# A change to a kernel

A Trainium2 kernel in Tile. Each change is traced through the code before it is run; then its result is given, and at the end why.

## The inputs

From the reference program:

~~~python
D_MODEL = 1024
BATCH = 1
SEQ = 256
DEPTH = 2
MIX_WIDTH = D_MODEL
SGU_CHUNK = 128
SGU_WIDTH = MIX_WIDTH // 2
SGU_GROUPS = 4
SGU_GROUP_DIM = SGU_WIDTH // SGU_GROUPS
ATT_WIDTH = MIX_WIDTH - SGU_WIDTH
ATT_HEAD_DIM = 64
ATT_HEADS = ATT_WIDTH // ATT_HEAD_DIM
IDX_HEADS = 4
IDX_HEAD_DIM = 64
TOPK_MAX = 256
ROPE_THETA = 500000.0
ROPE_FRACTION = 4
D_FF = 2816
Q_BLOCK = 128
RMS_EPS = 1e-6
N_MOD = 9
OFF_SGU_U = 0
OFF_SGU_V = OFF_SGU_U + SGU_WIDTH
OFF_Q = OFF_SGU_V + SGU_WIDTH
OFF_K = OFF_Q + ATT_WIDTH
OFF_V = OFF_K + ATT_WIDTH
OFF_IQ = OFF_V + ATT_WIDTH
OFF_IK = OFF_IQ + IDX_HEADS * IDX_HEAD_DIM
OFF_IW = OFF_IK + IDX_HEAD_DIM
PROJ_WIDTH = OFF_IW + IDX_HEADS
GRID_W = 64
CTX_LEN = 256
N_MIXERS = 2
N_ATTN_LAYERS = (DEPTH + N_MIXERS - 1) // N_MIXERS
N_LRU_LAYERS = DEPTH // N_MIXERS
HEAD_DIM = 64
N_HEADS = D_MODEL // HEAD_DIM
N_KV_HEADS = 4
GQA_GROUP = N_HEADS // N_KV_HEADS
WINDOW = 128
BLOCK = 128
ROPE_BASE = 10000.0
D_RNN = 1280
CONV_W = 4
def setup_inputs(seed=0):
    out = dict(first_inputs(seed))
    for name, value in second_inputs(seed + 1).items():
        if name != "x":
            out[name + "_2"] = value
    return out
def setup_inputs(seed=0):
    import zlib
    import numpy as np
    out = dict(_drawn_inputs(seed))
    spreads = {}
    factors = {'ada_b': 3.473,
     'norm_ffn1': 8.0,
     'norm_mix': 5.043,
     'sgu_b': 8.0,
     'norm_ffn2': 8.0,
     'final_norm': 8.068,
     'attn_sink_2': 64.0,
     'lru_conv_b_2': 18.49,
     'lru_b_a_2': 200.0,
     'lru_b_i_2': 200.0,
     'ada_b_2': 6.196,
     'norm_g_2': 3.566,
     'lru_w_a_2': 6.678,
     'lru_w_i_2': 3.135}
    for name, (base, spread) in spreads.items():
        noise = np.random.default_rng([zlib.crc32(name.encode()), seed]).standard_normal(out[name].shape)
        drawn = base * np.exp(spread * noise) if base else spread * noise
        out[name] = __import__('jax').numpy.asarray(drawn.astype(out[name].dtype))
    for name, factor in factors.items():
        out[name] = (out[name] * factor).astype(out[name].dtype)
    return out
~~~

## The kernel

This version passes the check below. Parts that the changes do not touch are left out, as marked.

~~~python
from contextlib import ExitStack
import numpy as np
import concourse.bass as bass
import concourse.tile as tile
from concourse import mybir
from concourse._compat import with_exitstack
F = mybir.dt.float32
FR = mybir.dt.float32r
I32 = mybir.dt.int32
AF = mybir.ActivationFunctionType
OP = mybir.AluOpType
AX = mybir.AxisListType
D = 1024
S = 256
KT = D // 128
DFF = 2816
DFF2 = 4096
DRNN = 1280
# ... lines 19 to 22 left out
C_ID, C_LOW, C_UP, C_INV, C_ROPE = 0, 128, 256, 384, 392
C_W = 648
def constants():
# ... lines 26 to 30 left out
    inv = (10000.0 ** (-np.arange(0, 32, 2) / 32)).astype(np.float32)
    n = np.arange(S)
    ar = (n // 64).astype(np.float32)[:, None] * inv
    ac = (n % 64).astype(np.float32)[:, None] * inv
# ... lines 35 to 37 left out
    sin = (np.sin(ang) * sign).reshape(2, 128, 64).transpose(1, 0, 2)
    c[:, C_ROPE:C_ROPE + 128] = cos.reshape(128, 128)
    c[:, C_ROPE + 128:] = sin.reshape(128, 128)
    c[:, C_INV:C_INV + 8] = (500000.0 ** (-np.arange(0, 16, 2) / 16)).astype(np.float32)
    return c
class Step:
# ... lines 44 to 51 stand in the diff
    n = int(np.prod(dims))
    v = t[:, :n]
    if len(dims) == 1:
        return v
    if len(dims) == 2:
# ... lines 57 to 63 stand in the diff
        pool = lambda name, bufs, **k: ctx.enter_context(tc.tile_pool(name=name, bufs=bufs, **k))
        self.p_const = pool("const", 1)
        self.p_raw = pool("raw", self.RAW)
        self.p_hi = pool("whi", self.HI)
        self.p_lo = pool("wlo", self.HI)
        self.p_g = pool("g", 26)
        self.p_h = pool("h", 12)
        self.p_sm = pool("sm", 6)
        self.p_ps = pool("ps", 8, space=bass.MemoryType.PSUM)
        self.uid = 0
        self.steps = []
# ... lines 75 to 77 left out
    def const(self, n, name, dt=F):
        return self.p_const.tile([128, n], dt, name=name, tag=name)
    def g(self, dt=F):
        return self.p_g.tile([128, 1024], dt, name=self.name("g"), tag="g")
    def h(self, dt=F):
        return self.p_h.tile([128, 512], dt, name=self.name("h"), tag="h")
    def sm(self):
        return self.p_sm.tile([128, 32], F, name=self.name("s"), tag="s")
    def ps(self):
        return self.p_ps.tile([128, 512], F, name=self.name("ps"), tag="ps")
    def st(self, out, fn, chunks=(), pe=0.0, needs=(), gives=(), glue=False):
        out.append(Step(fn, list(chunks), pe, list(needs), list(gives), glue))
    def load(self, ch):
        nc = self.nc
        if ch.pre is not None:
            ch.pre()
        ch.raw = self.p_raw.tile([128, 1024], F, name=self.name("raw"), tag="raw")
        v = shaped(ch.raw, ch.dims)
# ... lines 96 to 102 stand in the diff
        lo = self.p_lo.tile([128, 1024], FR, name=self.name("wl"), tag="wl")
        n = ch.n
        nc.scalar.copy(out=hi[:, :n], in_=ch.raw[:, :n])
        nc.vector.tensor_tensor(out=lo[:, :n], in0=ch.raw[:, :n], in1=hi[:, :n].bitcast(F), op=OP.subtract)
        ch.hi, ch.lo = shaped(hi, ch.dims), shaped(lo, ch.dims)
# ... lines 108 to 138 stand in the diff
            return main
        total = sum(s.pe for s in main) or 1.0
        out, j, t = [], 0, 0.0
        for s in main:
            out.append(s)
            t += s.pe
            while j < len(aux) and (j + 1) * total <= t * len(aux) * 1.0001:
                out.append(aux[j])
# ... lines 147 to 149 left out
    def merge(main, fill, plan):
# ... lines 151 to 153 left out
        tm, tf = sum(s.pe for s in main), sum(s.pe for s in fill) or 1.0
# ... lines 155 to 157 left out
        while i < len(main) or j < len(fill):
            rm = ready(main[i]) if i < len(main) else float("inf")
            rf = ready(fill[j]) if j < len(fill) else float("inf")
            if i < len(main) and main[i].pe == 0 and rm < float("inf"):
                take = main
            elif j < len(fill) and fill[j].pe == 0 and rf < float("inf"):
                take = fill
            elif i < len(main) and main[i].glue:
                take = main
            elif j < len(fill) and fill[j].glue:
                take = fill
            elif rm <= t and not (rf <= t and df / tf < plan(dm / tm)):
                take = main
            elif rf <= t or rf < rm:
                take = fill
            else:
                take = main
            if take is main:
                s, r, i = main[i], rm, i + 1
# ... lines 177 to 180 left out
            assert r < float("inf"), (s.needs, i, j)
# ... lines 182 to 188 left out
            out.append(s)
        return out
    def put_split(self, hi, lo, src):
        self.nc.scalar.copy(out=hi, in_=src)
        self.nc.vector.tensor_tensor(out=lo, in0=src, in1=hi.bitcast(F), op=OP.subtract)
    def rstd(self, ss, n=1):
        nc = self.nc
        r = self.sm()
        nc.vector.tensor_scalar(out=r[:, :n], in0=ss, scalar1=1.0 / D, scalar2=EPS, op0=OP.mult, op1=OP.add)
        nc.gpsimd.tensor_tensor(out=r[:, 8:8 + n], in0=r[:, :n], in1=self.mhalf[:, :n], op=OP.pow)
        return r[:, 8:8 + n]
    def mm3(self, out, wh, wl, xh, xl, first, last):
        mm = self.nc.tensor.matmul
        mm(out, wh, xh, start=first, stop=False)
        mm(out, wh, xl, start=False, stop=False)
        mm(out, wl, xh, start=False, stop=last)
    def setup(self):
# ... lines 206 to 225 stand in the diff
        nc.vector.memset(one[:, :128], 1.0)
        self.ones = self.const(128, "ones", FR)
        nc.vector.tensor_copy(out=self.ones, in_=one[:, :128])
        self.ccol = self.const(24, "ccol")
# ... lines 230 to 236 stand in the diff
        nc.vector.tensor_copy(out=pf[:, :2], in_=pos)
# ... lines 238 to 244 stand in the diff
        c2 = float(np.float32(np.floor((two_pi - c1) * 2 ** 21) / 2 ** 21))
        c3 = float(np.float32(two_pi - c1 - c2))
        for out, quarter in ((self.rsin, 0.0), (self.rcos, 0.25)):
            k, r = self.sm(), self.sm()
            kk, rr = k[:, :16], r[:, :16]
            nc.vector.tensor_scalar(out=kk, in0=an[:, :16], scalar1=float(1.0 / two_pi), scalar2=quarter,
                                    op0=OP.mult, op1=OP.add)
            nc.vector.tensor_scalar(out=kk, in0=kk, scalar1=magic, scalar2=None, op0=OP.add)
            nc.vector.tensor_scalar(out=kk, in0=kk, scalar1=magic, scalar2=None, op0=OP.subtract)
            src = an[:, :16]
            for cpart in (c1, c2, c3):
                nc.vector.scalar_tensor_tensor(out=rr, in0=kk, scalar=-cpart, in1=src, op0=OP.mult, op1=OP.add)
                src = rr
            if quarter:
                nc.vector.tensor_scalar(out=rr, in0=rr, scalar1=float(np.pi / 2), scalar2=None, op0=OP.add)
# ... lines 260 to 273 stand in the diff
        nc.tensor.transpose(p[:, :110], rows[:110, :128], self.ident[:110, :110])
        nc.vector.tensor_copy(out=self.lv, in_=p[:, :110])
        lam = self.lv[:, 90:110]
        a, e, y, q = self.sm()[:, :20], self.sm()[:, :20], self.sm()[:, :20], self.sm()[:, :20]
        nc.vector.tensor_scalar(out=a, in0=lam, scalar1=-1.0, scalar2=None, op0=OP.mult)
        nc.vector.tensor_tensor(out=e, in0=lam, in1=a, op=OP.min)
        nc.scalar.activation(out=e, in_=e, func=AF.Exp)
        nc.vector.tensor_scalar(out=y, in0=e, scalar1=2.0, scalar2=None, op0=OP.add)
# ... lines 282 to 285 left out
        for n in range(17, 0, -2):
            nc.vector.tensor_tensor(out=q, in0=q, in1=e, op=OP.mult)
            nc.vector.tensor_scalar(out=q, in0=q, scalar1=2.0 / n, scalar2=None, op0=OP.add)
        nc.vector.tensor_tensor(out=q, in0=q, in1=y, op=OP.mult)
        nc.vector.scalar_tensor_tensor(out=q, in0=a, scalar=0.0, in1=q, op0=OP.max, op1=OP.add)
# ... lines 291 to 299 stand in the diff
        return g
    def ada(self, w, b, j, c0, kind, dst, gain=None):
        nc, out = self.nc, []
        st = {}
        col = slice(j * D, (j + 1) * D)
        def pre():
            st["acc"] = self.g()
# ... lines 307 to 318 stand in the diff
            if gain is not None:
                st["gain"] = self.bcast_row(gain)
        self.st(out, parts, gives=[((id(dst), 0), 3.0)])
        def fin():
            hi, lo = st["hi"], st["lo"]
            d = self.g()
            for c in range(2):
                p = self.ps()
                cs = slice(c * 512, (c + 1) * 512)
                nc.tensor.matmul(p, self.ones, hi[:, cs], start=True, stop=False)
                nc.tensor.matmul(p, self.ones, lo[:, cs], start=False, stop=True)
                if kind == "scale":
                    nc.vector.scalar_tensor_tensor(out=d[:, cs], in0=p, scalar=1.0, in1=st["gain"][:, cs],
                                                   op0=OP.add, op1=OP.mult)
                elif kind == "gate":
                    nc.vector.tensor_tensor(out=d[:, cs], in0=p, in1=st["gain"][:, cs], op=OP.mult)
                else:
                    nc.scalar.activation(out=d[:, cs], in_=p, func=AF.Copy, scale=0.5 if kind == "half" else 1.0)
            dst[0] = d
            st.clear()
        self.st(out, fin, pe=0.9, needs=[(id(dst), 0)], gives=[((id(dst), 1), 1.5)])
        return out
    def adas(self, *vectors):
        out, late = [], None
        for v in vectors:
            v = list(v)
            fin = v.pop()
            if late is not None:
                v.insert(2, late)
            late = fin
            out += v
        return out + [late]
    def norm(self, x, A, SH, hT, e, vec_events=False):
        nc = self.nc
        chains, trs = [], []
        for tt in range(2):
            st = {}
            def chain(tt=tt, st=st):
# ... lines 357 to 360 left out
                nc.vector.tensor_tensor(out=h, in0=h, in1=SH[0], op=OP.add)
# ... lines 362 to 364 left out
            def tr(tt=tt, st=st):
                if tt == 0:
                    hT[:] = [self.g(FR).rearrange("p (k t) -> p k t", k=4) for _ in range(4)]
                h = st.pop("h")
                for half in range(2):
                    p = self.blocks_T(h[:, half * 512:(half + 1) * 512], 4)
                    ts = slice(tt * 128, (tt + 1) * 128)
# ... lines 372 to 374 left out
            self.st(trs, tr, pe=1.0, needs=[(e, "h", tt)], gives=[((e, "T", tt), 2.2)])
        return chains + trs
    def in_mm(self, p, m, chunks, hT):
        for k in range(KT):
            ch, kk = chunks[k // 4], k % 4
            cs = slice(m * 128, (m + 1) * 128)
            self.mm3(p[:, m], ch.hi[:, kk, cs], ch.lo[:, kk, cs], hT[k // 4][:, kk], hT[2 + k // 4][:, kk],
                     k == 0, k == KT - 1)
    def in_pair(self, out, w, c0, hT, done, needs=(), gives=()):
        ch = [Chunk([(None, w[h * 512:(h + 1) * 512, c0:c0 + 256].rearrange("(k p) c -> p k c", p=128))], (4, 256))
              for h in range(2)]
        st = {}
        def a():
            st["p"] = self.ps().rearrange("p (m t) -> p m t", m=2)
            self.in_mm(st["p"], 0, ch, hT)
        def b():
            self.in_mm(st["p"], 1, ch, hT)
            for c in ch:
                c.hi = c.lo = None
            done(st.pop("p"))
        self.st(out, a, ch, 2.65, needs=needs)
        self.st(out, b, [], 2.65, gives=gives, glue=True)
# ... lines 397 to 399 left out
    def tok_chunks(self, out, w, r0, nk, c0, n, src, done, needs=(), gives=()):
        st = {}
        for q in range(nk // 2):
            rows = slice(r0 + q * 256, r0 + (q + 1) * 256)
            ch = Chunk([(None, w[rows, c0:c0 + n].rearrange("(k p) c -> p k c", p=128))], (2, n))
            def fn(q=q, ch=ch):
                if q == 0:
                    st["p"] = [self.ps(), self.ps()]
                mm = self.nc.tensor.matmul
                for kk in range(2):
                    k = q * 2 + kk
                    xh, xl = src(k)
                    for tt in range(2):
                        ts = slice(tt * 128, (tt + 1) * 128)
                        o = st["p"][tt][:, :n]
                        mm(o, xh[:, ts], ch.hi[:, kk], start=k == 0, stop=False)
                        mm(o, xh[:, ts], ch.lo[:, kk], start=False, stop=False)
                        mm(o, xl[:, ts], ch.hi[:, kk], start=False, stop=k == nk - 1)
                ch.hi = ch.lo = None
                if q == nk // 2 - 1:
                    done(st.pop("p"))
            self.st(out, fn, [ch], 2.65 * n / 512, needs=needs if q == 0 else (), gives=gives if q == nk // 2 - 1 else ())
    def out_mm(self, acc, ch, ah, al, tt, first, last):
        mm = self.nc.tensor.matmul
        ts = slice(tt * 128, (tt + 1) * 128)
        for c in range(2):
            cs = slice(c * 512, (c + 1) * 512)
            o = acc[2 * tt + c]
            mm(o, ah[:, ts], ch.hi[:, cs], start=first, stop=False)
            mm(o, ah[:, ts], ch.lo[:, cs], start=False, stop=False)
        for c in range(2):
            cs = slice(c * 512, (c + 1) * 512)
            mm(acc[2 * tt + c], al[:, ts], ch.hi[:, cs], start=False, stop=last)
    def out_steps(self, w, order, act, e, finish, gives, tail=4):
        per, acc = [], []
        nk = len(order)
        chs = {k: Chunk([(None, w[k * 128:(k + 1) * 128, :])], (D,)) for k in order}
        def use(k, tts):
            if k == order[0] and 0 in tts:
                acc[:] = [self.ps() for _ in range(4)]
            for tt in tts:
                self.out_mm(acc, chs[k], act[k][0], act[k][1], tt, k == order[0], k == order[-1])
                if k == order[-1]:
                    finish(acc, tt)
            if 1 in tts:
                chs[k].hi = chs[k].lo = act[k] = None
        for k in order[:nk - tail]:
            out = []
            self.st(out, lambda k=k: use(k, (0, 1)), [chs[k]], 2.65, needs=[(e, "a", k)])
            per.append(out)
        last = []
        for tt in range(2):
            for k in order[nk - tail:]:
                self.st(last, lambda tt=tt, k=k: use(k, (tt,)), [chs[k]] if tt == 0 else [], 1.32,
                        needs=[(e, "a", k)], gives=[gives(tt)] if k == order[-1] else (), glue=tt + k > order[nk - tail])
        return per, last
    def add_gated(self, x, y, tt, G):
        nc = self.nc
        for c in range(2):
            cs = slice(c * 512, (c + 1) * 512)
            u = self.h()
            nc.vector.tensor_tensor(out=u, in0=y[c], in1=G[0][:, cs], op=OP.mult)
            nc.vector.tensor_tensor(out=x[:, tt, cs], in0=x[:, tt, cs], in1=u, op=OP.add)
    def add_normed(self, x, y, tt, G):
# ... lines 464 to 468 left out
        nc.vector.tensor_tensor(out=ss[:, 2:3], in0=ss[:, 0:1], in1=ss[:, 1:2], op=OP.add)
        r = self.rstd(ss[:, 2:3])
        for c in range(2):
            cs = slice(c * 512, (c + 1) * 512)
            u = self.h()
            nc.vector.scalar_tensor_tensor(out=u, in0=y[c], scalar=r, in1=G[0][:, cs], op0=OP.mult, op1=OP.mult)
            nc.vector.tensor_tensor(out=x[:, tt, cs], in0=x[:, tt, cs], in1=u, op=OP.add)
# ... lines 476 to 485 left out
        out, st = [], {}
# ... lines 487 to 520 left out
    def ctx_out(self, out, w, r0, nk, act, y, first, needs, gives):
        nc = self.nc
        def done(c):
            def fn(p):
                cs = slice(c * 512, (c + 1) * 512)
                if first and c == 0:
                    y[:] = [self.g(), self.g()]
                for tt in range(2):
                    if first:
                        nc.scalar.copy(out=y[tt][:, cs], in_=p[tt])
                    else:
                        nc.vector.tensor_tensor(out=y[tt][:, cs], in0=y[tt][:, cs], in1=p[tt], op=OP.add)
                if c == 1:
                    act[:] = [None] * nk
# ... lines 535 to 569 left out
    def mix(self, l, hT, e, finish, gives):
        nc, t = self.nc, self.t
        w = t["mix_w_in"][l]
        out, st = [], {}
        Q0, K0, V0, I0 = 1024, 1536, 2048, 2560
        tsl = [slice(0, 128), slice(128, 256)]
        def prep_sgu():
            raw = self.h().rearrange("p (g s) -> p g s", g=4)
# ... lines 578 to 722 left out
        def pv(m):
            o = self.ps()
            for j in range(3):
                for a in range(2):
                    rows = slice(a * 64, a * 64 + 64)
# ... lines 728 to 735 left out
                st["at"] = self.act_tile()
# ... lines 737 to 765 left out
        E = lambda *k: (e,) + k
        self.tok_chunks(out, w, 0, KT, I0, 324, ht, got_i, needs=hn, gives=[(E("i"), 4.5)])
        self.tok_chunks(out, w, 0, KT, K0, 512, ht, got_qk("k"), gives=[(E("kt"), 5.5)])
        self.st(out, prep_i)
        self.st(out, idx_T, pe=0.7, needs=[E("i")], gives=[(E("iT"), 1.5)])
# ... lines 771 to 775 left out
        self.st(out, k_T, pe=0.9, needs=[E("kt")])
        self.tok_chunks(out, w, 0, KT, V0, 512, ht, got_v)
        self.st(out, q_T, pe=0.9, needs=[E("qt")], gives=[(E("qT"), 1.2)])
        self.st(out, lambda: topk(0), gives=[(E("k0"), 6.0)])
        self.st(out, prep_sgu, gives=[(E("sw"), 4.0)])
        self.tok_chunks(out, w, 0, KT, 512, 512, ht, got_va)
        self.st(out, lambda: scores(1), pe=3.5, needs=[E("k1"), E("qT")], gives=[(E("P1"), 10.0)])
        self.in_pair(out, w, 0, hT, got_u(0), gives=[(E("u0"), 0.8)])
        self.st(out, lambda: scores(0), pe=1.8, needs=[E("k0")], gives=[(E("P0"), 8.0)])
        self.in_pair(out, w, 256, hT, got_u(1), gives=[(E("u1"), 0.8)])
        self.st(out, hT.clear)
        self.st(out, sgu_T, pe=0.5, needs=[E("sw")], gives=[(E("swT"), 1.0)])
# ... lines 788 to 811 left out
    def attn(self, hT, is_x, kv, e, finish, gives, y=None):
        nc, t = self.nc, self.t
        w = t["attn_w_qkv_2"][0]
        out, st = [], {}
        tsl = [slice(0, 128), slice(128, 256)]
        def got_kv(p):
            ks = []
            for _ in range(2):
# ... lines 820 to 822 left out
                ks.append(k)
            v = self.h().rearrange("p (t c) -> p t c", t=2)
            st["kd"] = []
            for tt in range(2):
# ... lines 827 to 829 left out
                if is_x:
# ... lines 831 to 834 left out
                st["kd"].append(kd)
            kv.append((ks, v))
# ... lines 837 to 844 left out
        def got_q(c):
            def got(p):
                st[f"qt{c}"] = []
                for tt in range(2):
                    q = self.h().rearrange("p (n k) -> p n k", k=64)
                    src = p[tt].rearrange("p (n k) -> p n k", k=64)
                    if is_x:
# ... lines 852 to 854 left out
                    st[f"qt{c}"].append(q)
            return got
        def q_T(c):
            q = self.g().rearrange("p (m t) -> p m t", m=4)
            for tt in range(2):
                p = self.blocks_T(st[f"qt{c}"][tt].rearrange("p n k -> p (n k)"), 4).rearrange("p (m t) -> p m t", m=4)
                nc.scalar.activation(out=q[:, :, tsl[tt]], in_=p, func=AF.Copy, scale=0.125)
            st[f"qt{c}"] = None
            st[f"q{c}"] = q
        def scores(j, tt):
            src = kv[::-1] if is_x else kv
# ... lines 866 to 869 left out
            for b in range(4 // per):
                p = self.ps().rearrange("p (h k) -> p h k", k=n)
                for i in range(per):
# ... lines 873 to 875 left out
                    for s, (ks, _) in enumerate(src):
                        nc.tensor.matmul(p[:, i, s * 256:(s + 1) * 256], q, ks[j // 2][:, j % 2, a],
                                         start=True, stop=True)
                if is_x:
                    o = p[:, 0, (1 - tt) * 128:(2 - tt) * 128]
                    nc.vector.tensor_tensor(out=o, in0=o, in1=self.up if tt else self.low, op=OP.add)
                nc.vector.tensor_reduce(out=mx[:, b * per:(b + 1) * per], in_=p, axis=AX.X, op=OP.max)
                banks.append(p)
            sk = self.sink[:, 4 * j:4 * j + 4]
            nc.vector.tensor_tensor(out=mx[:, 0:4], in0=mx[:, 0:4], in1=sk, op=OP.max)
            nc.vector.tensor_scalar(out=mx[:, 4:8], in0=mx[:, 0:4], scalar1=-1.0, scalar2=None, op0=OP.mult)
            nc.vector.tensor_tensor(out=mx[:, 8:12], in0=sk, in1=mx[:, 4:8], op=OP.add)
            nc.scalar.activation(out=mx[:, 8:12], in_=mx[:, 8:12], func=AF.Exp)
            P = []
            for i in range(4):
                if i % per == 0:
                    P.append(self.h().rearrange("p (h k) -> p h k", k=n))
                nc.scalar.activation(out=P[-1][:, i % per], in_=banks[i // per][:, i % per], func=AF.Exp,
                                     bias=mx[:, 4 + i:5 + i], accum_out=mx[:, 12 + i:13 + i])
            nc.vector.tensor_tensor(out=mx[:, 12:16], in0=mx[:, 12:16], in1=mx[:, 8:12], op=OP.add)
# ... lines 896 to 900 left out
        def p_T(j, tt):
            nk = 4 if is_x else 2
            if tt == 0:
                st[f"PT{j}"] = [(self.g() if is_x else self.h()).rearrange("p (k t) -> p k t", t=256) for _ in range(4)]
# ... lines 905 to 913 left out
        def pv(j):
            src = kv[::-1] if is_x else kv
            nk = 2 * len(src)
            ah, al = self.act_tile()
            for mm_ in range(2):
                o = self.ps()
# ... lines 920 to 927 left out
        def prep():
            tab = self.h()[:, :256]
            nc.sync.dma_start(out=tab, in_=t["cst"][:, C_ROPE:])
            st["rope"] = tab.rearrange("p (f t k) -> p f t k", f=2, t=2)
        if is_x:
# ... lines 933 to 935 left out
        E = lambda *k: (e,) + k
        z = 1.0 if is_x else 0.5
        self.tok_chunks(out, w, 0, KT, 1024, 512, ht, got_kv, needs=[E("T", 0), E("T", 1)], gives=[(E("kt"), 5.0)])
        self.tok_chunks(out, w, 0, KT, 0, 512, ht, got_q(0), gives=[(E("q0"), 5.0)])
        self.st(out, k_T, pe=0.9, needs=[E("kt")])
        self.tok_chunks(out, w, 0, KT, 512, 512, ht, got_q(1), gives=[(E("q1"), 5.0)])
        self.st(out, lambda: q_T(0), pe=0.9, needs=[E("q0")], gives=[(E("qT0"), 1.5)])
        self.st(out, hT.clear)
        self.st(out, lambda: q_T(1), pe=0.9, needs=[E("q1")], gives=[(E("qT1"), 1.5)])
        for n in range(9):
            if n < 8:
                j, tt = n // 2, n % 2
                self.st(out, lambda j=j, tt=tt: scores(j, tt), pe=3.5 * z, needs=[E(f"qT{j // 2}"), "kv"] if is_x else
                        [E(f"qT{j // 2}")], gives=[(E("P", j, tt), 7.0)])
            if n:
                j, tt = (n - 1) // 2, (n - 1) % 2
                self.st(out, lambda j=j, tt=tt: p_T(j, tt), pe=1.8 * z, needs=[E("P", j, tt)], gives=[(E("PT", j, tt), 1.5)])
                if tt:
                    self.st(out, lambda j=j: pv(j), pe=3.3 * z, needs=[E("PT", j, 0), E("PT", j, 1)],
                            gives=[(E("a", 2 * j + i), 1.5) for i in range(2)])
        def clear():
            st.clear()
            if is_x:
                kv.clear()
        self.st(out, clear, gives=[] if is_x else [("kv", 0.0)])
        if not is_x:
            self.ctx_out(out, t["attn_w_o_2"][0], 0, 8, act, y, True, [E("a", k) for k in range(8)], [((e, "y"), 1.0)])
            return out
        per, last = self.out_steps(t["attn_w_o_2"][0], list(range(8)), act, e, finish, gives)
        for s in per:
            out += s
        return out + last
    def lru(self, hT, is_x, carry, e, finish, gives):
# ... lines 969 to 984 stand in the diff
                                                       in1=u[:, m, lo:hi], op0=OP.mult, op1=OP.add)
                ux = self.g(FR).rearrange("p (s m t) -> p s m t", s=2, m=2)
# ... lines 987 to 1040 stand in the diff
                nc.scalar.activation(out=ge, in_=p, func=AF.Gelu_apprx_tanh)
                nc.vector.tensor_tensor(out=ge, in0=ge, in1=st.pop(f"y{n}"), op=OP.mult)
# ... lines 1043 to 1064 stand in the diff
            out += s
        return out + last
    def build(self, upto=99):
        nc, t = self.nc, self.t
        self.setup()
        x, c = self.xr, self.cr
        cell = lambda: [None]
        def vecs(w, b, l, j, c0, gains, kinds):
            cells = [cell(), cell(), cell()]
            steps = [self.ada(w[l], b[l], 3 * j + n, c0, kind, cl, gain)
                     for n, kind, cl, gain in zip((1, 0, 2), kinds, cells, gains)]
            return cells, steps
        xs, kv = [], []
        carry = self.const(20, "carry")
        ws, bs = t["ada_w"], t["ada_b"]
        for l in range(2):
            for j, nm in enumerate(("ffn1", "mix", "ffn2")):
                v = vecs(ws, bs, l, j, 0, (t["norm_" + nm][l], None, None),
                         ("scale", "copy", "copy" if nm == "mix" else "half"))
                xs.append((v, nm, l))
        ws, bs, ng = t["ada_w_2"], t["ada_b_2"], t["norm_g_2"]
        kinds = ("scale", "copy", "gate")
        gains = lambda l, j: (ng[l][2 * j], None, ng[l][2 * j + 1])
        for l in range(2):
            for j, nm in enumerate(("attn" if l == 0 else "lru", "mlp")):
                xs.append((vecs(ws, bs, l, j, 8, gains(l, j), kinds), nm, l))
        cs = [(vecs(ws, bs, 0, 0, 16, gains(0, 0), kinds), "attn"), (vecs(ws, bs, 0, 1, 16, gains(0, 1), kinds), "mlp"),
              (vecs(ws, bs, 1, 0, 16, gains(1, 0), kinds), "lru")]
        fill = []
        for i, ((cells, _), nm) in enumerate(cs):
# ... lines 1095 to 1097 left out
            if nm == "attn":
                fill += self.attn(hT, False, kv, e, None, None, y=y)
            elif nm == "mlp":
                fill += self.ctx_mlp(t["mlp_w1_2"][0], t["mlp_w2_2"][0], hT, y, e)
            else:
                fill += self.lru(hT, False, carry, e, None, None)
            if nm != "lru":
                def fin(y=y, G=G):
                    for tt in range(2):
                        self.add_normed(c, [y[tt][:, :512], y[tt][:, 512:]], tt, G)
                    y.clear()
                    G[0] = None
                self.st(fill, fin, needs=[(e, "y"), (id(G), 1)], gives=[((f"c{i + 1}", "x", tt), 8.0) for tt in range(2)])
# ... lines 1111 to 1119 stand in the diff
            hT, e = [], f"x{i}"
            if i == 6:
                self.st(main, self.final_norm, needs=[("x6", "y", 0), ("x6", "y", 1)],
                        gives=[(("x6", "x", tt), 5.0) for tt in range(2)])
            main += self.norm(x, A, SH, hT, e)
# ... lines 1125 to 1130 left out
            if nm == "mix":
                body = self.mix(l, hT, e, finish, gives)
            elif nm == "attn":
                body = self.attn(hT, True, kv, e, finish, gives)
            elif nm == "lru":
                body = self.lru(hT, True, carry, e, finish, gives)
            elif nm == "mlp":
                body = self.mlp(self.sqrelu_pair, t["mlp_w1_2"][l], t["mlp_w2_2"][l], hT, e, finish, gives)
            else:
# ... lines 1140 to 1145 stand in the diff
        self.emit(self.merge(main, fill, self.plan))
        y = t["out"][0].rearrange("(t p) d -> p t d", p=128)
        if upto == 6:
            self.final_norm()
        for tt in range(2):
            nc.sync.dma_start(out=y[:, tt], in_=x[:, tt])
# ... lines 1152 to 1154 left out
    def final_norm(self):
        nc, x = self.nc, self.xr
        gn = self.bcast_row(self.t["final_norm"])
        for tt in range(2):
# ... lines 1159 to 1166 left out
_INS = ["x", "c", "positions", "ada_w", "ada_b", "norm_ffn1", "ffn1_w_in", "ffn1_w_out", "norm_mix", "mix_w_in",
        "sgu_w", "sgu_b", "mix_w_out", "norm_ffn2", "ffn2_w_in", "ffn2_w_out", "final_norm", "c_2", "ctx_2", "c_ctx_2",
        "ada_w_2", "ada_b_2", "norm_g_2", "mlp_w1_2", "mlp_w2_2", "attn_w_qkv_2", "attn_w_o_2", "attn_sink_2",
        "lru_w_in_2", "lru_conv_w_2", "lru_conv_b_2", "lru_w_a_2", "lru_b_a_2", "lru_w_i_2", "lru_b_i_2", "lru_lam_2",
        "lru_w_out_2"]
def kernel(**inputs):
# ... lines 1173 to 1176 left out
    data["cst"] = constants()
# ... lines 1178 to 1181 left out
    aps["out"] = nc.dram_tensor("out_0_dram", (1, S, D), F, kind="ExternalOutput").ap()
# ... lines 1183 to 1186 left out
~~~

## The check

Each version is built for the chip and then run in the instruction-level simulator with its race detector on. The run must end, and the outputs must be finite and agree with the reference within bounds. A version can fail by a data race, a semaphore race, a deadlock, NaN or inf, wrong values, a read of memory that it has not written, or a refusal by the build. The simulator fills memory that was never written with NaN and refuses most reads of bytes that still belong to an earlier tile. Tile gives a tile its slot at its first write; tiles of one tag take their slots in the order in which the code first writes them, while other ready work may be reordered; a deadlock over slots is found when the kernel is built. The race detector takes semaphore waits and drains, with what follows from them, as order. Queue order serves between TensorE's matmuls and transposes, except in the row-tile case below; on another engine it does not order a compute instruction's write after an earlier compute instruction's read, whatever the distance. It also counts as data races, when nothing orders them, two engines on one PSUM bank and 32-partition quadrant, reads included; two matmuls from different row tiles of one tiling mode into one bank and quadrant; and two Pool instructions in which different Q7 cores both read or both write the same 16 partitions, the cores being counted from each operand's start partition. A wait on an engine's compute instruction covers its earlier compute instructions. Most reads of SBUF or PSUM bytes last written under another tensor's name are refused, padding included.

## Change 1, to the kernel above

~~~diff
--- before.py
+++ after.py
@@ -44,8 +44,8 @@
     def __init__(self, fn, chunks, pe, needs, gives, glue):
         self.fn, self.chunks, self.pe, self.needs, self.gives, self.glue = fn, chunks, pe, needs, gives, glue
 class Chunk:
-    def __init__(self, parts, dims, split=True, pre=None):
-        self.parts, self.dims, self.split, self.pre = parts, dims, split, pre
+    def __init__(self, parts, dims, use=None, pre=None):
+        self.parts, self.dims, self.use, self.pre = parts, dims, use, pre
         self.n = int(np.prod(dims))
         self.raw = self.hi = self.lo = None
 def shaped(t, dims):
@@ -57,7 +57,7 @@
         return v.rearrange("p (a b) -> p a b", a=dims[0])
     return v.rearrange("p (a b c) -> p a b c", a=dims[0], b=dims[1])
 class Builder:
-    LD, LS, RAW, HI = 12, 2, 5, 5
+    LS, RAW, HI = 2, 5, 5
     CG = 2
     def __init__(self, ctx, tc, t):
         self.tc, self.nc, self.t = tc, tc.nc, t
@@ -96,7 +96,9 @@
         for sel, ap in ch.parts:
             nc.sync.dma_start(out=v if sel is None else v[:, sel], in_=ap)
     def split(self, ch):
-        if not ch.split:
+        if ch.use is not None:
+            ch.use(ch.raw)
+            ch.raw = None
             return
         nc = self.nc
         hi = self.p_hi.tile([128, 1024], FR, name=self.name("wh"), tag="wh")
@@ -108,31 +110,25 @@
         ch.raw = None
     def emit(self, steps):
         chunks = [c for s in steps for c in s.chunks]
-        loaded = done = need = live = 0
+        loaded = done = need = 0
         held = []
         for s in steps:
             need += len(s.chunks)
             while True:
                 held = [c for c in held if c.hi is not None]
-                ahead = sum(c.split for c in chunks[need:done])
-                if loaded < min(len(chunks), need + self.LD) and live < self.RAW:
+                ahead = sum(c.use is None for c in chunks[need:done])
+                if loaded < len(chunks) and loaded - done < self.RAW:
                     self.load(chunks[loaded])
                     loaded += 1
-                    live += 1
-                elif done < loaded and (done < need or ahead < self.LS) and (not chunks[done].split or len(held) < self.HI):
+                elif done < loaded and (done < need or ahead < self.LS) and (chunks[done].use or len(held) < self.HI):
                     self.split(chunks[done])
-                    if chunks[done].split:
-                        live -= 1
+                    if chunks[done].use is None:
                         held.append(chunks[done])
                     done += 1
                 else:
                     break
-            assert done >= need, (len(held), live)
+            assert done >= need, (len(held), loaded, done, need)
             s.fn()
-            for c in s.chunks:
-                if not c.split:
-                    c.raw = None
-                    live -= 1
     @staticmethod
     def weave(main, aux):
         if not aux:
@@ -206,20 +202,14 @@
         nc, t = self.nc, self.t
         cst = self.const(C_ROPE, "cst")
         nc.scalar.dma_start(out=cst, in_=t["cst"][:, :C_ROPE])
-        cc = self.g()
+        cc = self.h()
         for j, nm in enumerate(("c", "c_2", "c_ctx_2")):
             src = t[nm] if nm == "c_ctx_2" else t[nm][0]
             nc.scalar.dma_start(out=cc[8 * j:8 * j + 8, :128], in_=src.rearrange("(k p) -> k p", p=128))
-        pos = self.p_const.tile([128, 2], I32, name="pos", tag="pos")
-        nc.scalar.dma_start(out=pos, in_=t["positions"][0].rearrange("(t p) -> p t", p=128),
-                            allow_slow_non_contiguous=True)
-        self.xr = self.const(2 * D, "xr").rearrange("p (t d) -> p t d", t=2)
-        self.cr = self.const(2 * D, "cr").rearrange("p (t d) -> p t d", t=2)
-        nc.scalar.dma_start(out=self.xr, in_=t["x"][0].rearrange("(t p) d -> p t d", p=128))
-        nc.scalar.dma_start(out=self.cr, in_=t["ctx_2"][0].rearrange("(t p) d -> p t d", p=128))
         self.ident = cst[:, C_ID:C_ID + 128]
         self.low = cst[:, C_LOW:C_LOW + 128]
         self.up = cst[:, C_UP:C_UP + 128]
+        self.inv = cst[:, C_INV:C_INV + 8]
         self.mhalf = self.const(8, "mhalf")
         nc.vector.memset(self.mhalf, -0.5)
         one = self.h()
@@ -230,7 +220,16 @@
         p = self.ps()
         nc.tensor.transpose(p[:, :24], cc[:24, :128], self.ident[:24, :24])
         nc.scalar.activation(out=self.ccol, in_=p[:, :24], func=AF.Silu)
-        inv = cst[:, C_INV:C_INV + 8]
+        self.xr = self.const(2 * D, "xr").rearrange("p (t d) -> p t d", t=2)
+        self.cr = self.const(2 * D, "cr").rearrange("p (t d) -> p t d", t=2)
+    def load_x(self):
+        for tt in range(2):
+            self.nc.sync.dma_start(out=self.xr[:, tt], in_=self.t["x"][0, tt * 128:(tt + 1) * 128, :])
+    def setup_rope(self):
+        nc, t = self.nc, self.t
+        pos = self.p_const.tile([128, 2], I32, name="pos", tag="pos")
+        nc.sync.dma_start(out=pos, in_=t["positions"][0].rearrange("(t p) -> p t", p=128),
+                          allow_slow_non_contiguous=True)
         self.rcos = self.const(16, "rcos").rearrange("p (t k) -> p t k", t=2)
         self.rsin = self.const(16, "rsin").rearrange("p (t k) -> p t k", t=2)
         pf = self.sm()
@@ -238,7 +237,7 @@
         an = self.sm()
         ang = an[:, :16].rearrange("p (t k) -> p t k", t=2)
         nc.vector.tensor_tensor(out=ang, in0=pf[:, :2, None].to_broadcast([128, 2, 8]),
-                                in1=inv[:, None, :].to_broadcast([128, 2, 8]), op=OP.mult)
+                                in1=self.inv[:, None, :].to_broadcast([128, 2, 8]), op=OP.mult)
         magic = 12582912.0
         two_pi = 2.0 * np.pi
         c1 = float(np.float32(6.28125))
@@ -260,14 +259,22 @@
             lim = 3.1415925
             nc.vector.tensor_scalar(out=rr, in0=rr, scalar1=lim, scalar2=-lim, op0=OP.min, op1=OP.max)
             nc.scalar.activation(out=out, in_=rr.rearrange("p (t k) -> p t k", t=2), func=AF.Sin)
-        rows = self.g()
+    def setup_ctx(self):
+        nc, t = self.nc, self.t
+        nc.sync.dma_start(out=self.cr, in_=t["ctx_2"][0].rearrange("(t p) d -> p t d", p=128))
+        self.sink = self.const(16, "sink")
+        sk = t["attn_sink_2"]
+        nc.sync.dma_start(out=self.sink, in_=bass.AP(tensor=sk.tensor, offset=sk.offset, ap=[[0, 128], [1, 16]]))
+    def setup_lru(self):
+        nc, t = self.nc, self.t
+        rows = self.h()
         self.lv = self.const(110, "lv")
         r0 = 0
         self.lvo = {}
         for nm, ap in (("cw", t["lru_conv_w_2"][0]), ("cb", t["lru_conv_b_2"]), ("ba", t["lru_b_a_2"][0]),
                        ("bi", t["lru_b_i_2"][0]), ("lam", t["lru_lam_2"][0])):
             n = ap.shape[0] * 10
-            nc.scalar.dma_start(out=rows[r0:r0 + n, :128], in_=ap.rearrange("a (m p) -> (a m) p", p=128))
+            nc.sync.dma_start(out=rows[r0:r0 + n, :128], in_=ap.rearrange("a (m p) -> (a m) p", p=128))
             self.lvo[nm] = r0
             r0 += n
         p = self.ps()
@@ -291,9 +298,6 @@
         self.kl = self.const(40, "kl")
         nc.vector.tensor_scalar(out=self.kl[:, :20], in0=q, scalar1=-8.0, scalar2=None, op0=OP.mult)
         nc.vector.tensor_scalar(out=self.kl[:, 20:], in0=q, scalar1=-4.0, scalar2=None, op0=OP.mult)
-        self.sink = self.const(16, "sink")
-        sk = t["attn_sink_2"]
-        nc.scalar.dma_start(out=self.sink, in_=bass.AP(tensor=sk.tensor, offset=sk.offset, ap=[[0, 128], [1, 16]]))
     def bcast_row(self, ap):
         g = self.g()
         self.nc.sync.dma_start(out=g, in_=bass.AP(tensor=ap.tensor, offset=ap.offset, ap=[[0, 128], [1, D]]))
@@ -307,12 +311,12 @@
             nc.gpsimd.memset(st["acc"], 0.0)
             nc.sync.dma_start(out=st["acc"][0:1, :], in_=b[None, col])
         for k in range(KT):
-            ch = Chunk([(None, w[k * 128:(k + 1) * 128, col])], (D,), split=False, pre=pre if k == 0 else None)
-            def fn(k=k, ch=ch):
+            def use(raw, k=k):
                 a = st["acc"]
-                nc.vector.scalar_tensor_tensor(out=a, in0=ch.raw, scalar=self.ccol[:, c0 + k:c0 + k + 1],
+                nc.vector.scalar_tensor_tensor(out=a, in0=raw, scalar=self.ccol[:, c0 + k:c0 + k + 1],
                                                in1=a, op0=OP.mult, op1=OP.add)
-            self.st(out, fn, [ch])
+            ch = Chunk([(None, w[k * 128:(k + 1) * 128, col])], (D,), use=use, pre=pre if k == 0 else None)
+            self.st(out, lambda: None, [ch])
         def parts():
             st["hi"], st["lo"] = self.g(FR), self.g(FR)
             self.put_split(st["hi"], st["lo"], st.pop("acc"))
@@ -969,16 +973,16 @@
         nc, t = self.nc, self.t
         w = t["lru_w_in_2"][0]
         out, st = [], {"sc": {}}
-        lv, o = self.lv, self.lvo
+        col = lambda nm, j: self.lv[:, self.lvo[nm] + j:self.lvo[nm] + j + 1]
         act = [None] * 10
         def got_rec(n):
             def got(p):
                 u = self.h().rearrange("p (m t) -> p m t", m=2)
                 for m in range(2):
                     c = 2 * n + m
-                    tap = lambda j: lv[:, o["cw"] + 10 * j + c:o["cw"] + 10 * j + c + 1]
+                    tap = lambda j: col("cw", 10 * j + c)
                     nc.vector.tensor_scalar(out=u[:, m], in0=p[:, m], scalar1=tap(2),
-                                            scalar2=lv[:, o["cb"] + c:o["cb"] + c + 1], op0=OP.mult, op1=OP.add)
+                                            scalar2=col("cb", c), op0=OP.mult, op1=OP.add)
                     for j, lo, hi in ((0, 2, 256), (1, 1, 256), (3, 0, 255)):
                         sh = j - 2
                         nc.vector.scalar_tensor_tensor(out=u[:, m, lo:hi], in0=p[:, m, lo + sh:hi + sh], scalar=tap(j),
@@ -987,54 +991,57 @@
                 self.put_split(ux[:, 0], ux[:, 1], u)
                 st[f"u{n}"], st[f"x{n}"] = u, ux
             return got
-        def gates(n, chs):
+        def gates(n, d, ch):
             def fn():
-                ux, u = st[f"x{n}"], st[f"u{n}"]
-                rs, is_, as_ = [], [], []
-                for d, ch in enumerate(chs):
-                    for mat, bias, res in ((0, "ba", rs), (1, "bi", is_)):
-                        p = self.ps().rearrange("p (m t) -> p m t", m=2)
-                        for m in range(2):
-                            cs = slice(m * 128, (m + 1) * 128)
-                            for k in range(2):
-                                self.mm3(p[:, m], ch.hi[:, mat, k, cs], ch.lo[:, mat, k, cs], ux[:, 0, k], ux[:, 1, k],
-                                         k == 0, k == 1)
-                        s = self.h().rearrange("p (m t) -> p m t", m=2)
-                        for m in range(2):
-                            b = o[bias] + 10 * d + 2 * n + m
-                            nc.scalar.activation(out=s[:, m], in_=p[:, m], func=AF.Sigmoid, bias=lv[:, b:b + 1])
-                        res.append(s)
-                    ch.hi = ch.lo = None
-                for d in range(2):
-                    nc.vector.tensor_tensor(out=is_[d], in0=is_[d], in1=u, op=OP.mult)
-                    a = self.h().rearrange("p (m t) -> p m t", m=2)
+                ux = st[f"x{n}"]
+                for mat, bias in ((0, "ba"), (1, "bi")):
+                    p = self.ps().rearrange("p (m t) -> p m t", m=2)
                     for m in range(2):
-                        c = 10 * d + 2 * n + m
-                        nc.scalar.activation(out=a[:, m], in_=rs[d][:, m], func=AF.Exp, scale=self.kl[:, c:c + 1])
-                        nc.scalar.activation(out=rs[d][:, m], in_=rs[d][:, m], func=AF.Tanh,
-                                             scale=self.kl[:, 20 + c:21 + c])
-                    as_.append(a)
-                ys = []
-                for d in range(2):
-                    a, r, i = as_[d], rs[d], is_[d]
-                    nc.scalar.activation(out=r, in_=r, func=AF.Sqrt, scale=-1.0)
-                    nc.vector.scalar_tensor_tensor(out=r, in0=a, scalar=1.0, in1=r, op0=OP.add, op1=OP.mult)
-                    nc.vector.tensor_tensor(out=i, in0=i, in1=r, op=OP.mult)
-                    y = self.h().rearrange("p (m t) -> p m t", m=2)
+                        cs = slice(m * 128, (m + 1) * 128)
+                        for k in range(2):
+                            self.mm3(p[:, m], ch.hi[:, mat, k, cs], ch.lo[:, mat, k, cs], ux[:, 0, k], ux[:, 1, k],
+                                     k == 0, k == 1)
+                    s = self.h().rearrange("p (m t) -> p m t", m=2)
                     for m in range(2):
-                        c = 10 * d + 2 * n + m
-                        v = (lambda z: z[:, m, ::-1]) if d else (lambda z: z[:, m])
-                        nc.vector.tensor_tensor_scan(out=v(y), data0=v(a), data1=v(i),
-                                                     initial=carry[:, c:c + 1] if is_x else 0.0, op0=OP.mult, op1=OP.add)
-                        if not is_x:
-                            z = 0 if d else 255
-                            nc.vector.tensor_copy(out=carry[:, c:c + 1], in_=y[:, m, z:z + 1])
-                    ys.append(y)
-                st[f"x{n}"] = st[f"u{n}"] = None
-                if is_x:
-                    nc.vector.tensor_tensor(out=ys[1], in0=ys[1], in1=ys[0], op=OP.add)
-                    st[f"y{n}"] = ys[1]
+                        nc.scalar.activation(out=s[:, m], in_=p[:, m], func=AF.Sigmoid, bias=col(bias, 10 * d + 2 * n + m))
+                    st[f"{bias}{n}{d}"] = s
+                ch.hi = ch.lo = None
+                i = st[f"bi{n}{d}"]
+                nc.vector.tensor_tensor(out=i, in0=i, in1=st[f"u{n}"], op=OP.mult)
+                if d:
+                    st[f"x{n}"] = st[f"u{n}"] = None
             return fn
+        def decay(n):
+            for d in range(2):
+                r = st[f"ba{n}{d}"]
+                a = self.h().rearrange("p (m t) -> p m t", m=2)
+                for m in range(2):
+                    c = 10 * d + 2 * n + m
+                    nc.scalar.activation(out=a[:, m], in_=r[:, m], func=AF.Exp, scale=self.kl[:, c:c + 1])
+                    nc.scalar.activation(out=r[:, m], in_=r[:, m], func=AF.Tanh, scale=self.kl[:, 20 + c:21 + c])
+                st[f"a{n}{d}"] = a
+        def scan(n):
+            for d in range(2):
+                r = st[f"ba{n}{d}"]
+                nc.scalar.activation(out=r, in_=r, func=AF.Sqrt, scale=-1.0)
+            ys = []
+            for d in range(2):
+                a, r, i = st.pop(f"a{n}{d}"), st.pop(f"ba{n}{d}"), st.pop(f"bi{n}{d}")
+                nc.vector.scalar_tensor_tensor(out=r, in0=a, scalar=1.0, in1=r, op0=OP.add, op1=OP.mult)
+                nc.vector.tensor_tensor(out=i, in0=i, in1=r, op=OP.mult)
+                y = r
+                for m in range(2):
+                    c = 10 * d + 2 * n + m
+                    v = (lambda z: z[:, m, ::-1]) if d else (lambda z: z[:, m])
+                    nc.vector.tensor_tensor_scan(out=v(y), data0=v(a), data1=v(i),
+                                                 initial=carry[:, c:c + 1] if is_x else 0.0, op0=OP.mult, op1=OP.add)
+                    if not is_x:
+                        z = 0 if d else 255
+                        nc.vector.tensor_copy(out=carry[:, c:c + 1], in_=y[:, m, z:z + 1])
+                ys.append(y)
+            if is_x:
+                nc.vector.tensor_tensor(out=ys[1], in0=ys[1], in1=ys[0], op=OP.add)
+                st[f"y{n}"] = ys[1]
         def got_gate(n):
             def got(p):
                 ge = self.h().rearrange("p (m t) -> p m t", m=2)
@@ -1043,22 +1050,44 @@
                 self.put_act(act, 2 * n, ge)
             return got
         E = lambda *k: (e,) + k
-        gsteps = []
-        for n in range(5):
-            self.in_pair(out, w, DRNN + n * 256, hT, got_rec(n), needs=[E("T", 0), E("T", 1)] if n == 0 else (),
-                         gives=[(E("u", n), 5.0)])
-            chs = [Chunk([(slice(mat, mat + 1), t[nm][0, d, n].rearrange("(k p) c -> p k c", p=128)[:, None])
-                          for mat, nm in ((0, "lru_w_a_2"), (1, "lru_w_i_2"))], (2, 2, 256)) for d in range(2)]
-            self.st(gsteps, gates(n, chs), chs, 5.2, needs=[E("u", n)] + (["carry"] if is_x else []),
-                    gives=[(E("y", n), 16.0)] + ([("carry", 16.0)] if not is_x else []))
-            if n >= 1:
-                out.append(gsteps[n - 1])
-        out.append(gsteps[4])
+        def rec(n):
+            o = []
+            self.in_pair(o, w, DRNN + n * 256, hT, got_rec(n), needs=[E("T", 0), E("T", 1)] if n == 0 else (),
+                         gives=[(E("u", n), 6.0)])
+            return o
+        def gate_mm(n):
+            o = []
+            for d in range(2):
+                ch = Chunk([(slice(mat, mat + 1), t[nm][0, d, n].rearrange("(k p) c -> p k c", p=128)[:, None])
+                            for mat, nm in ((0, "lru_w_a_2"), (1, "lru_w_i_2"))], (2, 2, 256))
+                self.st(o, gates(n, d, ch), [ch], 2.65, needs=[E("u", n)])
+            return o
+        def tail(n):
+            o = []
+            self.st(o, lambda: decay(n))
+            self.st(o, lambda: scan(n), needs=["carry"] if is_x and n == 0 else (), gives=[(E("y", n), 9.0)] +
+                    ([("carry", 6.0)] if not is_x and n == 4 else []))
+            return o
+        def gate(n):
+            o = []
+            self.in_pair(o, w, n * 256, hT, got_gate(n), needs=[E("y", n)],
+                         gives=[(E("a", 2 * n + j), 3.0) for j in range(2)])
+            return o
+        out += rec(0)
+        for n in range(1, 5):
+            r, g, tl = rec(n), gate_mm(n - 1), tail(n - 1)
+            out += [r[0], r[1], g[0], g[1]]
+            if n > 1:
+                out.insert(len(out) - 3, late[0])
+                out.insert(len(out) - 1, late[1])
+            late = tl
+        g = gate_mm(4)
+        out += [g[0], late[0], g[1], late[1]] + tail(4)
         if not is_x:
             self.st(out, lambda: (hT.clear(), st.clear()))
             return out
         for n in range(5):
-            self.in_pair(out, w, n * 256, hT, got_gate(n), gives=[(E("a", 2 * n + j), 3.0) for j in range(2)])
+            out += gate(n)
         self.st(out, lambda: (hT.clear(), st.clear()))
         per, last = self.out_steps(t["lru_w_out_2"][0], list(range(10)), act, e, finish, gives)
         for s in per:
@@ -1111,9 +1140,14 @@
         extra = {0: cs[0][0][1][:2], 2: cs[0][0][1][2:], 3: cs[1][0][1][:2], 5: cs[1][0][1][2:], 6: cs[2][0][1][:2]}
         main = []
         n = min(upto, len(xs))
-        main += self.adas(*xs[0][0][1][:2])
-        self.st(main, lambda: None, gives=[(("x0", "x", 0), 0.0), (("x0", "x", 1), 0.0), (("c0", "x", 0), 0.0),
-                                           (("c0", "x", 1), 0.0)])
+        first = self.adas(*xs[0][0][1][:2])
+        main += first[:8]
+        self.st(main, self.load_x, gives=[(("x0", "x", 0), 0.0), (("x0", "x", 1), 0.0)])
+        main += first[8:]
+        late = []
+        self.st(late, self.setup_rope)
+        self.st(late, self.setup_ctx, gives=[(("c0", "x", 0), 4.0), (("c0", "x", 1), 4.0)])
+        self.st(late, self.setup_lru, pe=0.1)
         for i in range(n):
             (cells, asteps), nm, l = xs[i]
             A, SH, G = cells
@@ -1140,6 +1174,9 @@
                 body = self.mlp(self.swiglu_pair, t[nm + "_w_in"][l], t[nm + "_w_out"][l], hT, e, finish, gives)
             vs = [asteps[2]] + (xs[i + 1][0][1][:2] if i + 1 < n else []) + (extra.get(i, []) if upto > 6 else [])
             cut = len(body) - 8
+            if i == 0:
+                body[8:8] = late
+                cut += len(late)
             main += self.weave(body[:cut], self.adas(*vs)) + body[cut:]
         if upto <= 6:
             fill = []
~~~

### Trace

1. The hunks, in order.
- `Chunk`: `split` becomes `use`.
- `LD` removed; `RAW, HI = 5, 5` stay.
- `split`: a `use` chunk runs `ch.use(ch.raw)` (tag "raw").
- `emit`: `live` replaced by `loaded - done`.
- `setup`: `cc` moves from tag "g" to "h"; `pos`, x and ctx loads leave; `self.inv` added.
- New `load_x`, `setup_rope`; `an` reads `self.inv`.
- New `setup_ctx` (`cr`, `sink`), `setup_lru` (`rows` in "h", sync queue, one "ps" tile, four "s" tiles); old `sink` load removed.
- `ada`: accumulation moves into `use`.
- `lru`: lazy `col`; `gates` split into `gates`, `decay`, `scan`; `y = r`; new step order; tags "h", "g", "ps".
- `build`: `load_x` after `first[:8]`; `late` inserted at `body[8:8]`.

2. Raw ring, 5 slots. `loaded - done < self.RAW` counts chunks loaded and not yet split. Load 6 is written only once `done` is 1, when the reader of raw 1 (the split or `use`) stands earlier in the code. No slot cycle arises there.

3. How far does `split` run ahead? `ahead` counts only weight chunks, and `chunks[done].use` bypasses the `HI` test. At step 1, `need` = 1 and `ahead` = 0: chunks 0–15 (two `ada` vectors) are all loaded and used, then two weight chunks are split, `ahead` = 2, and the loop breaks. A run of `use` chunks therefore ends at two weight chunks past `need`, or earlier where the `HI` test stops a weight chunk. Weight hi tiles are still bounded by `len(held) < self.HI`.

4. Can `use` or `pre` see the wrong `st`? Each `ada` call owns its `st`. `pre` runs in `load` of chunk 0, before any `use`. `parts` follows eight steps that carry the chunks, and `assert done >= need` puts all eight uses before `st.pop("acc")`. `st.clear()` in `fin` comes later still. `use` reads `self.ccol`, which `setup` writes before `emit`. This closes.

5. Tag "g", 26 slots. `acc` is now written up to 5 chunks past `done` plus the run of step 3; before, it was bounded by `live < 5` past the consuming step. With `use` chunks woven between weight chunks, one or two more `acc` tiles may be open. `cc` and `rows` left the tag. The full count needs left-out lines and cannot be formed.

6. `setup`. `cc` is [128, 512]; rows 0:8, 8:16 and 16:24, columns :128 are written, and `cc[:24, :128]` is read. `self.xr` is first written in `load_x`, at `main[8]`, ahead of `self.norm(x, ...)`. Both halves are loaded before either is read.

7. `late`. `setup_rope` lands in sub-layer 0; `rcos` and `rsin` are new names there, and `mix` is i = 1, later in `main`. `setup_ctx` gives `("c0", "x", tt)`; the fill steps that need it are in lines left out. `self.sink` is read inside `scores`, a closure run at emit time. Fill `lru` follows fill `attn` and `mlp`, so `self.lv` and `self.kl` exist by then, and `col` looks them up lazily. `rows`: 40 + 10 + 20 + 20 + 20 = 110 rows, matching `rows[:110, :128]`.

8. "s" and "ps" in `late`. `setup_rope` takes `pf`, `an` and two pairs `k, r`: six tiles for six slots, `pf` dead after `ang`. `setup_lru` holds four. Its `ps` tile is written and copied out within the step. An `in_pair` holds one bank, `out_steps` four, so the total is at most 6 of 8 in `main`. A foreign "s" tile held across these steps is not shown.

9. Order in `lru`. n = 1: r0, r1, g0, g1. n = 2: the four are appended; `insert(len(out) - 3, late[0])` gives r0, decay, r1, g0, g1; `insert(len(out) - 1, late[1])` gives r0(2), decay(0), r1(2), g0(1), scan(0), g1(1). `r[1]` has `glue=True`, but decay has `pe == 0` and is taken at once by `merge`. End: g0(4), decay(3), g1(4), scan(3), decay(4), scan(4). Every key is set before it is popped: `ba{n}{d}` by gates(n) before decay(n), `a{n}{d}` before scan(n), and `y{n}` before `gate(n)`.

10. `y = r`. `r` is last read by `i = i * r`; the scan then writes it, reading `a` and `i` (in the x pass `carry` too), not `r`. Tile tracks this write after read on the tile. `carry` is given at the context's scan(4) and needed at the x scan(0), so all 20 columns are written first.

11. Tag "h", `pool("h", 12)`, x pass (`is_x`). Does the live count stay within 12? Each tile lives until its last reader in code. `ys[1]` is the tile `ba{n}1`; it stays until `got_gate(n)`, after all scans.
- rec(0): u0, 1. rec(1): u1, 2.
- g0(0): +2, 4. g1(0): +2, 6; u0 ends, 5.
- n = 2: decay(0) +2, 7; u2, 8; g0(1), 10; scan(0) frees a00, a01, bi00, bi01, ba00, 5; g1(1), 7; u1 ends, 6.
- n = 3: decay(1), 8; u3, 9; g0(2), 11; scan(1), 6; g1(2), 8; then 7.
- n = 4: holding y0, y1, u3 and four gate tiles of n = 2. decay(2), 9; u4, 10; g0(3), 12; scan(2), 7; g1(3), 9; then 8.
- End: holding y0, y1, y2, u4, ba30, bi30, ba31, bi31. g0(4) adds ba40, bi40: 10. decay(3) adds a30, a31: 12. g1(4) now asks for ba41, the 13th, and bi41, the 14th.

12. Can a slot free up through reordered work? In the loop trips scan precedes g1; at the end `[g[0], late[0], g[1], late[1]]` puts scan(3) after g1(4). Yet scan(3) writes no new "h" tile, since `y = r`. Its inputs a30, a31, ba3d, bi3d, and `carry` are all complete, and none depends on ba41. The sigmoid that first writes ba41 waits for a slot; other ready work may be reordered, so the two `Sqrt` activations and the vector work of scan(3) can go ahead. That frees five slots: 7, plus ba41 and bi41, 9; u4 ends, 8; decay(4), 10; scan(4), 5. The count of 14 in step 11 is a count in code order only; in an order that Tile permits the peak is 12.

13. Does scan(3) need any other slot? It uses no "ps", "g" or "s" tile, so the two banks held by g1(4) do not block it. The margin is nil at g0(3) and decay(3); at g0(3) scan(2) is likewise free to run, and decay(3) waits only on earlier work. Fill tiles are gone by then, as `"carry"` ends the fill's scans. In the context pass no `y` is kept: the peak is about 10, with `main` steps interleaved. Short-lived `main` tiles wait for a scan; longer-held ones are in lines left out.

14. Removed waits. The per-n `"carry"` need is replaced as in step 10; `gate(n)` gains `needs=[E("y", n)]`. Sqrt input is `-tanh(kl * r)` with unchanged arithmetic. New DMAs are SBUF/DRAM on the sync queue, plain copies.

15. Weighing. No fault certain on every schedule was found. The riskiest new access is the first write of `s` in g1(4), the 13th "h" tile in code order; `y = r` closes it, leaving scan(3) free of slot needs. A slot deadlock at build, in "h" or in "g" (step 5), is the remaining possible failure. The forecast is a pass.

Verdict before the run: it passes the check (chance of passing: 60 in 100).

### Result

The version deadlocked.

~~~text
DeadlockException: Deadlock detected!
Tile h3375_18766 (needed by I-18767, InstActivation from kernel.py::1006) is waiting for a slot of tag 'h' of pool 'h' (bufs=12); all of that tag's slots are held by h3267_18108, h3296_18294, h3326_18480, h3343_18588, h3350_18622, h3352_18638, h3357_18672, h3359_18688, h3365_18714, h3367_18730, h3368_18734, h3369_18739.
Tile raw3380_18819 (needed by I-18820, InstDMACopy from kernel.py::97) is waiting for a slot of tag 'raw' of pool 'raw' (bufs=5); all of that tag's slots are held by raw3348_18607, raw3355_18657, raw3360_18693, raw3363_18699, raw3373_18751.
If the tiles on a line above must be live at the same time, raise bufs= for their tag or give some of them another tag.
  line 1220, in kernel: with tile.TileContext(nc) as tc:
~~~

## Why change 1 failed

Another version passed the same check. Against the failing version:

~~~diff
--- before.py
+++ after.py
@@ -995,53 +995,48 @@
             def fn():
                 ux = st[f"x{n}"]
                 for mat, bias in ((0, "ba"), (1, "bi")):
+                    if d == 0:
+                        st[f"{bias}{n}"] = self.g().rearrange("p (d m t) -> p d m t", d=2, m=2)
                     p = self.ps().rearrange("p (m t) -> p m t", m=2)
                     for m in range(2):
                         cs = slice(m * 128, (m + 1) * 128)
                         for k in range(2):
                             self.mm3(p[:, m], ch.hi[:, mat, k, cs], ch.lo[:, mat, k, cs], ux[:, 0, k], ux[:, 1, k],
                                      k == 0, k == 1)
-                    s = self.h().rearrange("p (m t) -> p m t", m=2)
                     for m in range(2):
-                        nc.scalar.activation(out=s[:, m], in_=p[:, m], func=AF.Sigmoid, bias=col(bias, 10 * d + 2 * n + m))
-                    st[f"{bias}{n}{d}"] = s
+                        nc.scalar.activation(out=st[f"{bias}{n}"][:, d, m], in_=p[:, m], func=AF.Sigmoid,
+                                             bias=col(bias, 10 * d + 2 * n + m))
                 ch.hi = ch.lo = None
-                i = st[f"bi{n}{d}"]
-                nc.vector.tensor_tensor(out=i, in0=i, in1=st[f"u{n}"], op=OP.mult)
                 if d:
+                    i = st[f"bi{n}"]
+                    nc.vector.tensor_tensor(out=i, in0=i, in1=st[f"u{n}"][:, None].to_broadcast([128, 2, 2, 256]),
+                                            op=OP.mult)
                     st[f"x{n}"] = st[f"u{n}"] = None
             return fn
         def decay(n):
+            r = st[f"ba{n}"]
+            a = st[f"a{n}"] = self.g().rearrange("p (d m t) -> p d m t", d=2, m=2)
             for d in range(2):
-                r = st[f"ba{n}{d}"]
-                a = self.h().rearrange("p (m t) -> p m t", m=2)
                 for m in range(2):
                     c = 10 * d + 2 * n + m
-                    nc.scalar.activation(out=a[:, m], in_=r[:, m], func=AF.Exp, scale=self.kl[:, c:c + 1])
-                    nc.scalar.activation(out=r[:, m], in_=r[:, m], func=AF.Tanh, scale=self.kl[:, 20 + c:21 + c])
-                st[f"a{n}{d}"] = a
+                    nc.scalar.activation(out=a[:, d, m], in_=r[:, d, m], func=AF.Exp, scale=self.kl[:, c:c + 1])
+                    nc.scalar.activation(out=r[:, d, m], in_=r[:, d, m], func=AF.Tanh, scale=self.kl[:, 20 + c:21 + c])
         def scan(n):
+            a, r, i = st.pop(f"a{n}"), st.pop(f"ba{n}"), st.pop(f"bi{n}")
+            nc.scalar.activation(out=r, in_=r, func=AF.Sqrt, scale=-1.0)
+            nc.vector.scalar_tensor_tensor(out=r, in0=a, scalar=1.0, in1=r, op0=OP.add, op1=OP.mult)
+            nc.vector.tensor_tensor(out=i, in0=i, in1=r, op=OP.mult)
             for d in range(2):
-                r = st[f"ba{n}{d}"]
-                nc.scalar.activation(out=r, in_=r, func=AF.Sqrt, scale=-1.0)
-            ys = []
-            for d in range(2):
-                a, r, i = st.pop(f"a{n}{d}"), st.pop(f"ba{n}{d}"), st.pop(f"bi{n}{d}")
-                nc.vector.scalar_tensor_tensor(out=r, in0=a, scalar=1.0, in1=r, op0=OP.add, op1=OP.mult)
-                nc.vector.tensor_tensor(out=i, in0=i, in1=r, op=OP.mult)
-                y = r
+                c0 = 10 * d + 2 * n
                 for m in range(2):
-                    c = 10 * d + 2 * n + m
-                    v = (lambda z: z[:, m, ::-1]) if d else (lambda z: z[:, m])
-                    nc.vector.tensor_tensor_scan(out=v(y), data0=v(a), data1=v(i),
-                                                 initial=carry[:, c:c + 1] if is_x else 0.0, op0=OP.mult, op1=OP.add)
-                    if not is_x:
-                        z = 0 if d else 255
-                        nc.vector.tensor_copy(out=carry[:, c:c + 1], in_=y[:, m, z:z + 1])
-                ys.append(y)
+                    v = (lambda z: z[:, d, m, ::-1]) if d else (lambda z: z[:, d, m])
+                    nc.vector.tensor_tensor_scan(out=v(r), data0=v(a), data1=v(i), op0=OP.mult, op1=OP.add,
+                                                 initial=carry[:, c0 + m:c0 + m + 1] if is_x else 0.0)
+                if not is_x:
+                    nc.vector.tensor_copy(out=carry[:, c0:c0 + 2], in_=r[:, d, :, 0 if d else 255])
             if is_x:
-                nc.vector.tensor_tensor(out=ys[1], in0=ys[1], in1=ys[0], op=OP.add)
-                st[f"y{n}"] = ys[1]
+                y = st[f"y{n}"] = self.h().rearrange("p (m t) -> p m t", m=2)
+                nc.vector.tensor_tensor(out=y, in0=r[:, 0], in1=r[:, 1], op=OP.add)
         def got_gate(n):
             def got(p):
                 ge = self.h().rearrange("p (m t) -> p m t", m=2)
~~~

The build ran out of slots of tag "h", `pool("h", 12)`. The waiting tile is first written at line 1006, which in the diff is the `Sigmoid` into `s = self.h()` in `gates`; the count below places it in the call for n = 4, d = 1 of the x pass. The cause is `out += [g[0], late[0], g[1], late[1]] + tail(4)`. Before `g[0]`, eight tiles are live: y0, y1, y2, u4 and the four gate tiles of n = 3. `g[0]` adds two, `decay(3)` adds two, and that makes the twelve holders the message lists (names matched by count). `g[1]` asks for a 13th. Slots come free only in `scan(3)`, written after `g[1]`.

The message shows the deciding fact: with all `bufs` slots held, the build did not bring the later `Sqrt` of `scan(3)` ahead of the waiting `Sigmoid`. Both are ScalarE instructions, and the Trainium skill, "PSUM — Partial Sum Buffer", states that this queue is strict FIFO on the chip; the message itself does not say why the build kept the written order. The "raw" wait likely follows, its splits using `nc.scalar.copy`. The passing kernel had no such overlap: one `gates` step finished its scans before the next began.

The repair is a cure. Gate and decay tiles become `self.g()` tiles holding both directions, and of the tiles counted above only `y` and `u` stay in "h"; the later `ge` of `got_gate` is unchanged.

On a chip. The build stops while the instructions are being ordered, so no program exists and nothing reaches a chip.

The trace in hindsight. Step 11 reached the cause with a correct count: "g1(4) now asks for ba41, the 13th, and bi41, the 14th." Step 12 threw it away: "other ready work may be reordered, so the two `Sqrt` activations and the vector work of scan(3) can go ahead." It turned "may" into a guarantee and never checked the engine. The printed code puts the waiting `AF.Sigmoid` and the releasing `AF.Sqrt` both on `nc.scalar`, with the `Sqrt` written later, and every release in `scan(3)` depends on that `Sqrt`. A code-order peak of 14 against 12 slots was the finding.

Step 12 is also false in "in an order that Tile permits the peak is 12": the build found no such order. Step 13 is right that scan(3) needs no other slot, but that did not let it run, and its "scan(2) is likewise free to run" rests on the assumption of step 12. Step 15 is false in "No fault certain on every schedule was found": the build refused the kernel. It is also false in "`y = r` closes it": that line saves an allocation, keeps `ba{n}1` live until `got_gate(n)`, and frees no slot before g1(4). Step 2 showed only that the raw ring has no cycle of its own.

To carry over. When a change interleaves pipeline stages that allocate from one tag, count the live tiles in code order, the hand-written tail included, and treat a peak above `bufs` as a deadlock where the release depends on a later instruction of the same engine as the waiting first write and that engine has to issue in the order written, as under `tc.manual_schedule`.
